# A change to a kernel

A Trainium2 kernel in raw Bass. Each change is traced through the code before it is run; then its result is given, and at the end why.

## The inputs

From the reference program:

~~~python
D_MODEL = 1024
BATCH = 1
SEQ = 512
DEPTH = 1
N_MEM = 256
GDN_HEADS = 8
GDN_DK = 128
GDN_DV = 128
GDN_KW = GDN_HEADS * GDN_DK
GDN_VW = GDN_HEADS * GDN_DV
SHORT_CONV = 4
CHUNK = 64
CONV_CH = D_MODEL
CONV_WIDTH = 31
XATTN_HEADS = 4
XATTN_HD = D_MODEL // XATTN_HEADS
D_FF = 2816
QKV_W = 2 * GDN_KW + GDN_VW
IN_SIZES = (QKV_W, GDN_VW, GDN_HEADS, GDN_HEADS, 2 * CONV_CH, 2 * D_MODEL)
IN_WIDTH = QKV_W + GDN_VW + 2 * GDN_HEADS + 2 * CONV_CH + 2 * D_MODEL
DN_ALPHA = (2 * DEPTH) ** 0.25
DN_BETA = (8 * DEPTH) ** -0.25
LN_EPS = 1e-5
RMS_EPS = 1e-6
_first_inputs = first_inputs
_narrow_inputs = first_inputs
HEAD_DIM = 64
RET_HEADS = 8
NSA_HEADS = 8
NSA_KV_HEADS = 2
NSA_GROUP = NSA_HEADS // NSA_KV_HEADS
D_RET = RET_HEADS * HEAD_DIM
D_NSA = NSA_HEADS * HEAD_DIM
D_MIX = D_RET + D_NSA
D_KV = NSA_KV_HEADS * HEAD_DIM
N_BRANCH = 3
RET_CHUNK = 128
ROPE_THETA = 10000.0
CMP_BLOCK = 32
CMP_STRIDE = 16
CMP_HIDDEN = 256
SLC_BLOCK = 64
SLC_TOPK = 16
EPS = 1e-6
def setup_inputs(seed=0):
    out = dict(first_inputs(seed))
    for name, value in second_inputs(seed + 1).items():
        if name != "x":
            out[name + "_2"] = value
    for name, value in third_inputs(seed + 2).items():
        if name != "x":
            out[name + "_3"] = value
    return out
def setup_inputs(seed=0):
    import zlib
    import numpy as np
    out = dict(_drawn_inputs(seed))
    spreads = {}
    factors = {'b_gate_3': 8.0}
    for name, (base, spread) in spreads.items():
        noise = np.random.default_rng([zlib.crc32(name.encode()), seed]).standard_normal(out[name].shape)
        drawn = base * np.exp(spread * noise) if base else spread * noise
        out[name] = __import__('jax').numpy.asarray(drawn.astype(out[name].dtype))
    for name, factor in factors.items():
        out[name] = (out[name] * factor).astype(out[name].dtype)
    return out
~~~

## The kernel

This version passes the check below. Parts that the changes do not touch are left out, as marked.

~~~python
import numpy as np
import concourse.bass as bass
from concourse import mybir
F32 = mybir.dt.float32
F32R = mybir.dt.float32r
ACT = mybir.ActivationFunctionType
ALU = mybir.AluOpType
AX = mybir.AxisListType
P = 128
T = 512
D = 1024
KC = D // P
NT = T // P
# ... lines 14 to 22 left out
CHUNK = 64
# ... lines 24 to 46 left out
FIRST_TILE, TILES = {}, {}
N_TILES = 0
for _name, _n in STREAM:
    FIRST_TILE[_name], TILES[_name] = N_TILES, _n
# ... lines 51 to 67 left out
class Signal:
    def __init__(self, sem):
        self.sem, self.base, self.pending, self.times = sem, 0, 0, 1
    def at(self, n):
        return n + self.base
    def n(self, by=1, times=1):
        self.pending += by * times
        return by
# ... lines 76 to 79 left out
        at = (nc.sbuf_base + 63) // 64 * 64
# ... lines 81 to 84 left out
        self.whi = place("weights_hi", [P, 2, 16, P], F32R, at + 2 * tile)
        self.wlo = place("weights_lo", [P, 2, 16, P], F32R, at + 4 * tile)
        at += 6 * tile
        self.xhi = place("x_hi", [P, KC, T], F32R, at)
        self.xlo = place("x_lo", [P, KC, T], F32R, at + KC * T * 4)
# ... lines 90 to 105 left out
        self.ps = nc.alloc_psum_tensor("psum", [P, 8, 512], F32)
    def s(self, name):
        if name not in self.signals:
            self.signals[name] = Signal(self.nc.alloc_semaphore(name))
        return self.signals[name]
# ... lines 111 to 120 left out
def span(names):
    names = [names] if isinstance(names, str) else names
    return FIRST_TILE[names[0]], sum(TILES[n] for n in names)
def tile_loop(eng, names, body, unroll=False, peeled=0):
    first, n = span(names)
    pairs = (n - peeled - 2) // 2
    done = peeled
    if pairs >= 2 and not unroll:
        with eng.Fori(0, pairs) as i:
            for j in range(2):
                g = first + peeled + j
                body(2 * i + (peeled + j), 2 * i + g, i + (g // 2 + 1), g % 2, pairs)
        done += 2 * pairs
    for t in range(done, n):
        g = first + t
        body(t, g, g // 2 + 1, g % 2, 1)
def stream_load(K, sp, name, between=None):
    raw_loaded, lo_ready = [K.s("raw_loaded_0"), K.s("raw_loaded_1")], K.s("lo_ready")
    def body(t, g, uses, slot, times):
        if between:
            between(sp, t)
        if isinstance(g, int) and g + 2 >= N_TILES:
            return
        sp.wait_ge(lo_ready.sem, g + 1)
        sp.dma_start(K.raw[:, slot, :, :], K.dram["stream"][bass.ds(g + 2, 1) if not isinstance(g, int)
                                                           else slice(g + 2, g + 3)].rearrange(
            "a p k n -> (a p) k n")).then_inc(raw_loaded[slot].sem, 16)
    tile_loop(sp, name, body, between is not None)
def split_hi(K, act, g, uses, slot, times):
    if isinstance(g, int) and g >= N_TILES:
        return
    act.wait_ge(K.s(f"raw_loaded_{slot}").sem, uses * 16)
    if not isinstance(g, int) or g >= 2:
        act.wait_ge(K.s("tile_done").sem, g - 1)
    K.nc.scalar.activation(K.whi[:, slot, :, :], K.raw[:, slot, :, :], ACT.Copy).then_inc(K.s("hi_ready").sem, 1)
def stream_split_lo(K, pool, name, after=None, ahead=False):
    def body(t, g, uses, slot, times):
        if after and t > 0:
            after(pool, t - 1)
        if isinstance(g, int) and g + 1 >= N_TILES:
            return
        pool.wait_ge(K.s("hi_ready").sem, g + 2)
        K.nc.gpsimd.tensor_tensor(K.wlo[:, 1 - slot, :, :], K.raw[:, 1 - slot, :, :],
                                  K.whi[:, 1 - slot, :, :].bitcast(F32),
                                  ALU.subtract).then_inc(K.s("lo_ready").sem, 1)
    if ahead == "half":
        split_lo_half(K, pool, span(name)[0] + 1, 1)
    tile_loop(pool, name, body, after is not None, int(bool(ahead)))
    if after:
        after(pool, span(name)[1] - 1)
def stream_act(K, act, name, evac=None, unroll=False, first=None, ahead=False):
    def body(t, g, uses, slot, times):
        if not (ahead and isinstance(t, int) and t == 0):
            split_hi(K, act, g + 1, uses + slot, 1 - slot, times)
        if first and isinstance(t, int) and t == 0:
            first()
        if evac:
            evac(t, g, slot, times)
    if ahead:
        body(0, span(name)[0], span(name)[0] // 2 + 1, span(name)[0] % 2, 1)
    tile_loop(act, name, body, unroll, int(bool(ahead)))
def stream_dve(K, dve, name, evac, unroll=False):
    tile_loop(dve, name, lambda t, g, uses, slot, times: evac(t, g, slot, times), unroll)
def three_products(K, out, whi, wlo, xhi, xlo, start, stop):
# ... lines 185 to 190 stand in the diff
    done = [K.s("first_done"), K.s("tile_done")]
    def body(t, g, uses, slot, times):
        pe.wait_ge(K.s("lo_ready").sem, g + 1)
        for j in range(2):
            pe.wait_ge(free[j].sem, free[j].at(t + (t0 - 1)))
            for k in range(KC):
                last = three_products(K, K.ps[:, 2 * slot + j, :n], K.whi[:, slot, 8 * j + k, :],
                                      K.wlo[:, slot, 8 * j + k, :], xhi[:, k, :n], xlo[:, k, :n],
                                      k == 0, k == KC - 1)
            last.then_inc(done[j].sem, 1)
            if mid and j == 0:
                mid(pe, t)
    if split:
        g = span(name)[0]
        slot = g % 2
        pe.wait_ge(K.s("lo_ready").sem, g + 1)
        for j in range(2):
            pe.wait_ge(free[j].sem, free[j].at(t0 - 1))
        for k in range(KC):
            if k == 0 and ready == "x_split":
                pe.wait_ge(K.s("x_hi_done").sem, K.s("x_hi_done").at(1))
                for j in range(2):
                    for n_, w in enumerate((K.whi, K.wlo)):
                        K.nc.tensor.matmul(K.ps[:, 2 * slot + j, :n], w[:, slot, 8 * j, :], xhi[:, 0, :n], start=n_ == 0, stop=False)
                pe.wait_ge(K.s(ready).sem, K.s(ready).at(1))
                for j in range(2):
                    K.nc.tensor.matmul(K.ps[:, 2 * slot + j, :n], K.whi[:, slot, 8 * j, :], xlo[:, 0, :n], start=False, stop=False)
                continue
            pe.wait_ge(K.s(ready).sem, K.s(ready).at(k + 1))
            for j in range(2):
                last = three_products(K, K.ps[:, 2 * slot + j, :n], K.whi[:, slot, 8 * j + k, :],
                                      K.wlo[:, slot, 8 * j + k, :], xhi[:, k, :n], xlo[:, k, :n],
                                      k == 0, k == KC - 1)
                if k == KC - 1:
                    last.then_inc(done[j].sem, 1)
    tile_loop(pe, name, body, peeled=peeled or int(split))
def wait_bank(K, eng, g, j):
    eng.wait_ge(K.s(("first_done", "tile_done")[j]).sem, g + 1)
def phase_start(K):
    nc, dram = K.nc, K.dram
    with nc.Block() as block:
        @block.sync
        def _(sp):
            for k, signal in ((0, K.s("reloaded")), (4, K.s("raw_loaded_0"))):
                sp.dma_start(K.raw[:, 0].rearrange("p (j k) n -> p j k n", k=KC)[:, :, k:k + 4, :],
                             dram["stream"][0].rearrange("p (j k) n -> p j k n", k=KC)[:, :, k:k + 4, :]).then_inc(signal.sem, signal.n(16) if k == 0 else 16)
# ... lines 237 to 242 left out
        def _(act):
            nc.scalar.nop().then_inc(K.s("bank_free_0").sem, K.s("bank_free_0").n(2))
        @block.vector
        def _(dve):
            nc.vector.nop().then_inc(K.s("bank_free_1").sem, K.s("bank_free_1").n(2))
    K.end_block()
class FirstSplit:
    def __init__(self, K):
        self.K = K
    def columns(self, tensor, k, n):
        return tensor[:, 0].rearrange("p (j k) n -> p j k n", k=KC)[:, :, k:k + n, :]
    def act(self, act):
        K, s = self.K, self.K.s
        act.wait_ge(s("reloaded").sem, s("reloaded").at(0))
        K.nc.scalar.activation(self.columns(K.whi, 0, 4), self.columns(K.raw, 0, 4), ACT.Copy).then_inc(s("half_hi").sem, s("half_hi").n())
        act.wait_ge(s("raw_loaded_0").sem, 16)
        K.nc.scalar.activation(self.columns(K.whi, 4, 4), self.columns(K.raw, 4, 4), ACT.Copy).then_inc(s("hi_ready").sem, 1)
        for c in range(2, KC):
# ... lines 261 to 264 left out
            K.nc.scalar.activation(K.xhi[:, c, :], K.A[:, c, :], ACT.Copy).then_inc(s("x_hi_act").sem, s("x_hi_act").n())
        split_hi(K, act, 1, 1, 1, 1)
    def pool(self, pool):
        K, s = self.K, self.K.s
        for k in range(0, KC, 2):
            pool.wait_ge((s("half_hi") if k < 4 else s("hi_ready")).sem, 1)
            K.nc.gpsimd.tensor_tensor(self.columns(K.wlo, k, 2), self.columns(K.raw, k, 2), self.columns(K.whi, k, 2).bitcast(F32),
                                      ALU.subtract).then_inc(s("norm_sum" if k < 6 else "lo_ready").sem, s("norm_sum").n() if k < 6 else 1)
    def dve(self, dve):
        dve.wait_ge(self.K.s("x_in_0").sem, 16)
        split_chunks(self.K, dve, 0, own=2)
    def pe(self, pe):
        K, s = self.K, self.K.s
        for j in range(2):
            pe.wait_ge(s(f"bank_free_{j}").sem, s(f"bank_free_{j}").at(-1))
        for k in range(KC):
            pe.wait_ge((s("half_hi") if k < 4 else s("hi_ready")).sem, 1)
            pe.wait_ge(s("x_split").sem, s("x_split").at(k + 1))
            for j in range(2):
                K.nc.tensor.matmul(K.ps[:, j, :], K.whi[:, 0, 8 * j + k, :], K.xhi[:, k, :], start=k == 0, stop=False)
                K.nc.tensor.matmul(K.ps[:, j, :], K.whi[:, 0, 8 * j + k, :], K.xlo[:, k, :], start=False, stop=False)
            pe.wait_ge(s("norm_sum" if k < 6 else "lo_ready").sem, k // 2 + 1 if k < 6 else 1)
            for j in range(2):
                last = K.nc.tensor.matmul(K.ps[:, j, :], K.wlo[:, 0, 8 * j + k, :], K.xhi[:, k, :], start=False, stop=k == KC - 1)
                if k == KC - 1:
                    last.then_inc(s(("first_done", "tile_done")[j]).sem, 1)
def split_ready(K, dve, c, unit, x, ready, n):
    hi, lo = x
    done, split = K.s("y_hi_done"), K.s("y_split")
    dve.wait_ge(ready.sem, ready.at(n))
    K.nc.vector.tensor_copy(hi[:, c, :], K.A[:, unit, :]).then_inc(done.sem, done.n())
    dve.wait_ge(done.sem, done.at(c + 1))
    K.nc.vector.tensor_tensor(lo[:, c, :], K.A[:, unit, :], hi[:, c, :].bitcast(F32), ALU.subtract).then_inc(
        split.sem, split.n())
def split_chunks(K, dve, unit, n=KC, width=T, x=None, own=KC):
    s, other = K.s("x_hi_done"), K.s("x_hi_act")
    xhi, xlo = x or (K.xhi, K.xlo)
    units = unit if isinstance(unit, list) else [unit + c for c in range(n)]
    for c in range(n + 1):
        if c < min(n, own):
            K.nc.vector.tensor_copy(xhi[:, c, :width], K.A[:, units[c], :width]).then_inc(s.sem, s.n())
        if c == 0:
            continue
        c -= 1
        if c < own:
            dve.wait_ge(s.sem, s.at(c + 1))
        else:
            dve.wait_ge(other.sem, other.at(c - own + 1))
        K.nc.vector.tensor_tensor(xlo[:, c, :width], K.A[:, units[c], :width],
                                  xhi[:, c, :width].bitcast(F32), ALU.subtract).then_inc(
            K.s("x_split").sem, K.s("x_split").n())
def cast_chunks(K, act, unit, own, width=T, x=None):
    s = K.s("x_hi_act")
    xhi, xlo = x or (K.xhi, K.xlo)
    units = unit if isinstance(unit, list) else [unit + c for c in range(KC)]
    for c in range(own, KC):
        K.nc.scalar.activation(xhi[:, c, :width], K.A[:, units[c], :width], ACT.Copy).then_inc(s.sem, s.n())
def phase_ffn_in(K, name, weight=0.5, norm=None):
    nc = K.nc
# ... lines 324 to 329 stand in the diff
            if isinstance(norm, FirstSplit):
                sp.dma_start(K.vecs[:, :], K.dram["vecs"]).then_inc(K.s("loaded").sem, 16)
                sp.dma_start(K.mats[:, :, :], K.dram["mats"]).then_inc(K.s("loaded").sem, 16)
                sp.dma_start(K.small[:, 0:320], K.dram["small"]).then_inc(K.s("loaded").sem, 16)
            stream_load(K, sp, name)
            if isinstance(norm, FirstSplit):
                sp.wait_ge(K.s("loaded").sem, 48)
        @block.gpsimd
        def _(pool):
            if norm:
                norm.pool(pool)
            stream_split_lo(K, pool, name, ahead=ahead)
        @block.tensor
# ... lines 343 to 357 stand in the diff
        def _(dve):
# ... lines 359 to 367 stand in the diff
                nc.vector.nop().then_inc(K.s("bank_free_1").sem, K.s("bank_free_1").n(1, times))
                at = bass.ds(t, 1) if not isinstance(t, int) else slice(t, t + 1)
                nc.vector.tensor_copy(K.hhi[:, at, :], h[:, slot:slot + 1, :]).then_inc(hhi_ready.sem, hhi_ready.n(1, times))
                dve.wait_ge(hhi_ready.sem, hhi_ready.at(t + 1))
                nc.vector.tensor_tensor(K.hlo[:, at, :], h[:, slot:slot + 1, :], K.hhi[:, at, :].bitcast(F32),
                                        ALU.subtract)
            stream_dve(K, dve, name, evac)
    K.end_block()
def phase_ffn_out(K, name):
    nc, s = K.nc, K.s
    first, n = FIRST_TILE[name], TILES[name]
    whole = n - 4
    norm = ShiftNorm(K, first + n - 1, lambda eng, c: eng.wait_ge(s("sum_taken").sem, s("sum_taken").at(c + 1)),
                     K.pair[:, 0:8, :], K.pair[:, 8:12, :], 0, whole)
    with nc.Block() as block:
        @block.sync
        def _(sp):
            stream_load(K, sp, name)
        @block.gpsimd
        def _(pool):
            stream_split_lo(K, pool, name, after=norm.pool_tile)
            norm.pool_last(pool)
        @block.scalar
        def _(act):
            stream_act(K, act, name, lambda t, g, slot, times: norm.act_tile(act, t), True)
            norm.act_last(act)
        @block.tensor
        def _(pe):
            def by_features(t, g, uses, slot, times):
                pe.wait_ge(K.s("lo_ready").sem, g + 1)
                for j in range(2):
                    f = bass.ds(2 * t + j, 1) if not isinstance(t, int) else slice(2 * t + j, 2 * t + j + 1)
                    for m in range(KC):
                        last = three_products(K, K.ps[:, m:m + 1, :], K.whi[:, slot, 8 * j + m, :],
                                              K.wlo[:, slot, 8 * j + m, :], K.hhi[:, f, :], K.hlo[:, f, :],
                                              isinstance(t, int) and t == 0 and j == 0, False)
                    last.then_inc(K.s(("first_done", "tile_done")[j]).sem, 1)
            def by_chunk(q, g, slot):
                pe.wait_ge(K.s("lo_ready").sem, g + 1)
                for j in range(2):
                    for k in range(8):
                        f = 2 * whole + k
                        last = three_products(K, K.ps[:, 2 * q + j, :], K.whi[:, slot, 8 * j + k, :], K.wlo[:, slot, 8 * j + k, :],
                                              K.hhi[:, f, :], K.hlo[:, f, :], False, k == 7)
                    last.then_inc(K.s(("first_done", "tile_done")[j]).sem, 1)
                    if j == 0:
                        norm.pe_mid(pe, q)
            by_features(0, first, 0, first % 2, 1)
            loops = (whole - 1) // 2
            with pe.Fori(0, loops) as i:
                for j in range(2):
                    by_features(2 * i + (1 + j), 2 * i + (first + 1 + j), 0, (first + 1 + j) % 2, loops)
            for t in range(1 + 2 * loops, whole):
                by_features(t, first + t, 0, (first + t) % 2, 1)
            for q in range(4):
                by_chunk(q, first + whole + q, (first + whole + q) % 2)
            norm.pe_last(pe)
        @block.vector
        def _(dve):
            for m in range(KC):
                wait_bank(K, dve, first + whole + m // 2, m % 2)
                norm.dve_ahead(dve, m)
                nc.vector.scalar_tensor_tensor(K.A[:, m, :], K.A[:, m, :], ALPHA, K.ps[:, m, :], ALU.mult,
                                               ALU.add).then_inc(s("sum_taken").sem, s("sum_taken").n())
# ... lines 432 to 434 left out
class ShiftNorm:
    MEAN, VAR, FACTOR, EARLY = 4, 5, 7, 2
    def __init__(self, K, last, wait_chunk, squares, scratch, shift_bank, t0=0, alpha=ALPHA):
        self.K, self.last, self.wait_chunk, self.squares, self.t0, self.alpha = K, last, wait_chunk, squares, t0, alpha
# ... lines 439 to 442 left out
    def centre(self, c, scale):
        s = self.K.s("centred")
        self.K.nc.vector.scalar_tensor_tensor(self.chunk(c), self.shift, -2.0 / scale, self.chunk(c), ALU.mult, ALU.add).then_inc(s.sem, s.n())
# ... lines 446 to 454 left out
    def dve_chunk(self, dve, c):
        K, s, v = self.K, self.K.s, self.K.nc.vector
# ... lines 457 to 459 left out
        if c == 1:
            self.wait_chunk(dve, 0)
            v.tensor_tensor(self.total, self.chunk(0), self.chunk(1), ALU.add).then_inc(s("shift_sum").sem, s("shift_sum").n())
        elif c < 4:
            dve.wait_ge(s("shift_sum").sem, s("shift_sum").at(c - 1))
            v.tensor_tensor(self.total, self.total, self.chunk(c), ALU.add).then_inc(s("shift_sum").sem, s("shift_sum").n())
# ... lines 466 to 469 left out
        if c in (5, 6):
# ... lines 471 to 473 left out
            v.tensor_tensor(self.moved, self.chunk(4) if c == 5 else self.moved, self.chunk(c), ALU.add).then_inc(
                s("moved_sum").sem, s("moved_sum").n())
    def dve_last(self, dve):
        K, s, v = self.K, self.K.s, self.K.nc.vector
# ... lines 478 to 488 left out
        K, s = self.K, self.K.s
# ... lines 490 to 494 left out
        K, s, mm = self.K, self.K.s, self.K.nc.tensor.matmul
# ... lines 496 to 520 left out
        K, s = self.K, self.K.s
# ... lines 522 to 524 left out
    def add_squares(self, pool, chunks):
        s = self.K.s
        for c in chunks:
# ... lines 528 to 530 left out
            self.K.nc.gpsimd.tensor_tensor(self.total_sq, self.squares[:, 0, :] if c == 1 else self.total_sq, self.squares[:, c, :],
                                           ALU.add).then_inc(s("square_sum").sem, s("square_sum").n())
# ... lines 533 to 539 left out
def split_hi_half(K, act, g, half):
    if g >= N_TILES:
        return
    slot, rows = g % 2, slice(8 * half, 8 * half + 8)
    if not half:
        act.wait_ge(K.s(f"raw_loaded_{slot}").sem, (g // 2 + 1) * 16)
        act.wait_ge(K.s("tile_done").sem, g - 1)
    ins = K.nc.scalar.activation(K.whi[:, slot, rows, :], K.raw[:, slot, rows, :], ACT.Copy)
    if half:
        ins.then_inc(K.s("hi_ready").sem, 1)
def hi_ahead(K, act, name):
    for half in range(2):
        split_hi_half(K, act, FIRST_TILE[name] + 1, half)
def lo_ahead(K, pool, name):
    for half in range(2):
        split_lo_half(K, pool, FIRST_TILE[name] + 1, half)
def split_lo_half(K, pool, g, half):
    if g >= N_TILES:
        return
    slot, rows = g % 2, slice(8 * half, 8 * half + 8)
    pool.wait_ge(K.s("hi_ready").sem, g + 1)
    ins = K.nc.gpsimd.tensor_tensor(K.wlo[:, slot, rows, :], K.raw[:, slot, rows, :], K.whi[:, slot, rows, :].bitcast(F32),
                                    ALU.subtract)
    if half:
        ins.then_inc(K.s("lo_ready").sem, 1)
class ShiftedAffine:
    def __init__(self, K, g, b, split=True, hi="x_hi_done", done="x_split"):
        self.hi, self.done = hi, done
        self.K, self.g, self.b, self.split = K, g, b, split
    def act(self, act, chunks=range(KC)):
        K, s = self.K, self.K.s
        for c in chunks:
            act.wait_ge(s("scaled").sem, s("scaled").at(c + 1))
            x, kw = K.A[:, c, :], {"bias": K.vec(self.b, c), "scale": K.vec(self.g, c)}
            if self.split:
                K.nc.scalar.activation(K.xhi[:, c, :], x, ACT.Identity, **kw).then_inc(s(self.hi).sem, s(self.hi).n())
            K.nc.scalar.activation(x, x, ACT.Identity, **kw).then_inc(s("normed").sem, s("normed").n())
    def dve(self, dve, same_block=False):
        K, s, v, early = self.K, self.K.s, self.K.nc.vector, ShiftNorm.EARLY
# ... lines 579 to 590 left out
    def pool(self, pool, chunks=range(KC)):
        K, s = self.K, self.K.s
        for c in chunks:
            pool.wait_ge(s(self.hi).sem, s(self.hi).at(c + 1))
            pool.wait_ge(s("normed").sem, s("normed").at(c + 1))
            K.nc.gpsimd.tensor_tensor(K.xlo[:, c, :], K.A[:, c, :], K.xhi[:, c, :].bitcast(F32), ALU.subtract).then_inc(
                s(self.done).sem, s(self.done).n())
class ConvNorm:
    MEAN, VAR, SHIFT, FACTOR = 4, 5, 6, 7
# ... lines 600 to 602 left out
        self.K = K
# ... lines 604 to 613 left out
        K, s, mm = self.K, self.K.s, self.K.nc.tensor.matmul
# ... lines 615 to 636 left out
        K, s = self.K, self.K.s
# ... lines 638 to 647 left out
        K, s = self.K, self.K.s
# ... lines 649 to 660 left out
    def act_gate(self, act):
        K, s = self.K, self.K.s
        g = FIRST_TILE["conv_out"] + 1
        act.wait_ge(s(f"raw_loaded_{g % 2}").sem, (g // 2 + 1) * 16)
        act.wait_ge(s("first_done").sem, g - 1)
        K.nc.scalar.activation(K.whi[:, g % 2, 0:8, :], K.raw[:, g % 2, 0:8, :], ACT.Copy).then_inc(
# ... lines 667 to 677 left out
    def add(self, pool, total, first, other, signal, c):
# ... lines 679 to 681 left out
        self.K.nc.gpsimd.tensor_tensor(total, first if c == 1 else total, other, ALU.add).then_inc(s.sem, s.n())
# ... lines 683 to 691 left out
        K, s = self.K, self.K.s
# ... lines 693 to 706 left out
        K, s, v = self.K, self.K.s, self.K.nc.vector
# ... lines 708 to 724 left out
def split_one(K, dve, c, unit, ready, n):
    dve.wait_ge(ready.sem, ready.at(n))
    K.nc.vector.tensor_copy(K.xhi[:, c, :], K.A[:, unit, :]).then_inc(K.s("x_hi_done").sem, K.s("x_hi_done").n())
def split_lows(K, pool, first_unit, also=None):
    for c in range(KC):
# ... lines 730 to 732 left out
        K.nc.gpsimd.tensor_tensor(K.xlo[:, c, :], K.A[:, first_unit + c, :], K.xhi[:, c, :].bitcast(F32),
                                  ALU.subtract).then_inc(K.s("x_split").sem, K.s("x_split").n())
class Affine:
    def __init__(self, K, src, g, b, func=ACT.Identity, split=True):
        self.K, self.src, self.g, self.b, self.func, self.split = K, src, g, b, func, split
    def act(self, act):
        K, s = self.K, self.K.s
        for c in range(KC):
# ... lines 741 to 743 left out
            K.nc.scalar.activation(K.xhi[:, c, :], x, self.func, bias=K.vec(self.b, c), scale=K.vec(self.g, c)).then_inc(
# ... lines 745 to 750 left out
        K, s = self.K, self.K.s
# ... lines 752 to 757 left out
def phase_stream(K, label, names, pe=None, act=None, dve=None, load=None, load_next=None, pe_last=None, presplit=None, presplit_to=None, width=T,
                 norm=None, beside=None, shift=None, ahead=False, between=None):
    with K.nc.Block() as block:
# ... lines 761 to 789 left out
        def _(act_):
            if norm:
                norm.act(act_)
            def evac(t, g, slot, times):
                if act:
                    act(act_, t, g, slot)
                if shift:
                    shift.act_tile(act_, t)
# ... lines 798 to 821 left out
def phase_glu(K):
    nc, s = K.nc, K.s
    sg = K.A[:, 48:50, :]
    def act(act, t, g, slot):
# ... lines 826 to 831 left out
        nc.scalar.activation(sg[:, slot, :], K.ps[:, 2 * slot + 1, :], ACT.Sigmoid).then_inc(s("sigmoid").sem, s("sigmoid").n())
    def dve(dve, t, g, slot):
# ... lines 834 to 838 left out
        nc.vector.nop().then_inc(*free_bank(K, 0))
        nc.vector.nop().then_inc(*free_bank(K, 1))
# ... lines 841 to 850 left out
def phase_projections(K):
# ... lines 852 to 854 left out
    norm = ConvNorm(K)
# ... lines 856 to 882 left out
    done, kept, squared = s("long_done"), s("long_kept"), s("squared")
# ... lines 884 to 898 left out
    def long_conv():
        latest = {}
        for n, (c, back) in enumerate(tap_order()):
            w, acc = K.vec("conv_w", 8 * (CONV_WIDTH - 1 - back) + c), accumulator(c)
            if back == 0:
# ... lines 904 to 907 left out
                if c < norm.AFTER:
                    ins = nc.vector.tensor_scalar(acc, K.A[:, 8 + c, :], w, K.vec("conv_b", c), ALU.mult, ALU.add)
                else:
                    nc.vector.wait_ge(s("shift_kept").sem, s("shift_kept").at(2))
                    ins = nc.vector.scalar_tensor_tensor(acc, K.A[:, 8 + c, :], w, K.ps[:, norm.SHIFT, :], ALU.mult, ALU.subtract)
            else:
                nc.vector.wait_ge(done.sem, done.at(latest[c]))
                ins = nc.vector.scalar_tensor_tensor(acc[:, back:], K.A[:, 8 + c, :T - back], w, acc[:, back:], ALU.mult, ALU.add)
            ins.then_inc(done.sem, done.n())
            latest[c] = n + 1
            yield
    def copy_conv(act, taps):
        while copy_conv.next < KC and order.index((copy_conv.next, CONV_WIDTH - 1)) < taps:
            c = copy_conv.next
            act.wait_ge(done.sem, done.at(order.index((c, CONV_WIDTH - 1)) + 1))
# ... lines 923 to 929 left out
    def dve(dve, t, g, slot):
        if t == 0:
            GdnGates(K).take(dve)
        if t < 12:
            short = s("short_done")
            for j in range(2):
# ... lines 936 to 940 left out
                for tap in range(SHORT_CONV - 1, -1, -1):
# ... lines 942 to 945 left out
                    else:
                        dve.wait_ge(short.sem, short.at(4 * c + back))
                        nc.vector.scalar_tensor_tensor(acc[:, back:], bank[:, :T - back], w, acc[:, back:],
                                                       ALU.mult, ALU.add).then_inc(short.sem, short.n())
                dve.wait_ge(short.sem, short.at(4 * c + 4))
                nc.vector.nop().then_inc(*free_bank(K, j))
        else:
            for j in range(2):
# ... lines 954 to 956 left out
                nc.vector.nop().then_inc(*free_bank(K, j))
# ... lines 958 to 960 left out
def phase_conv_out(K):
# ... lines 962 to 967 left out
    def dve(dve, t, g, slot):
        if t == 0:
            dve.wait_ge(s("reloaded").sem, s("reloaded").at(16))
        for j in range(2):
            c = 2 * t + j
            wait_bank(K, dve, g, j)
            nc.vector.scalar_tensor_tensor(K.A[:, 8 + c, :], K.ps[:, 2 * slot + j, :], K.vec("b_conv_out", c),
                                           K.A[:, c, :], ALU.add, ALU.mult).then_inc(*free_bank(K, j))
# ... lines 976 to 979 left out
class GdnGates:
    def __init__(self, K):
        self.K, self.by_token, self.a_in, self.b_in = K, K.ps[:, 6, 0:64], K.ps[:, 4, 0:32], K.ps[:, 4, 32:64]
    def f(self, at, n=32):
# ... lines 984 to 988 left out
    def link(self, dve, ins, n):
        step = self.K.s("gates_dve")
        ins.then_inc(step.sem, step.n())
        dve.wait_ge(step.sem, step.at(n))
    def take(self, dve):
        K = self.K
        K.nc.vector.tensor_copy(self.f(AB, 64), self.by_token).then_inc(K.s("ab_copied").sem, K.s("ab_copied").n())
    def pe_start(self, pe):
        K, s = self.K, self.K.s
# ... lines 998 to 1007 left out
        K, f, by_head, link, v = self.K, self.f, self.by_head, self.link, self.K.nc.vector
# ... lines 1009 to 1019 left out
        K, f, link, v = self.K, self.f, self.link, self.K.nc.vector
# ... lines 1021 to 1027 left out
    def act_first(self, act):
        K, f, a = self.K, self.f, self.K.nc.scalar
        done, dve_done = K.s("gates_act"), K.s("gates_dve")
        act.wait_ge(dve_done.sem, dve_done.at(3))
        a.activation(f(T1 + 32), f(T1 + 32), ACT.Exp).then_inc(done.sem, done.n())
        act.wait_ge(done.sem, done.at(1))
        a.activation(f(T1 + 64), f(T1 + 32), ACT.Ln, bias=K.eps(1.0)).then_inc(done.sem, done.n())
        a.activation(f(T1 + 96, 4), K.vec("a_log", 0, 4), ACT.Exp).then_inc(done.sem, done.n())
        a.activation(f(BETA), self.b_in, ACT.Sigmoid).then_inc(done.sem, done.n())
    def act_last(self, act):
        K, f, a = self.K, self.f, self.K.nc.scalar
        done, dve_done = K.s("gates_act"), K.s("gates_dve")
        act.wait_ge(dve_done.sem, dve_done.at(7))
        a.activation(f(BG), f(GC), ACT.Exp).then_inc(done.sem, done.n())
        act.wait_ge(dve_done.sem, dve_done.at(8))
        a.activation(f(KD), f(KD), ACT.Exp).then_inc(done.sem, done.n())
    def pe_last(self, pe):
        K = self.K
# ... lines 1046 to 1049 left out
def phase_head_norm(K, label, items, scratch, eps=RMS_EPS, after=None, store=False, source=None):
# ... lines 1051 to 1111 left out
def phase_gdn_matrices(K):
# ... lines 1113 to 1118 left out
    with nc.Block() as block:
# ... lines 1120 to 1133 left out
        def _(dve):
            def masked(h):
                dve.wait_ge(s("mat_sum").sem, s("mat_sum").at(h + 1))
                nc.vector.tensor_tensor(tiles_of(w(DEC, h)), tiles_of(K.ps[:, 4 * (h % 2), :]), over_tiles(K.mat("chunk_neg")),
                                        ALU.add).then_inc(s("mat_dec").sem, s("mat_dec").n())
# ... lines 1139 to 1339 left out
def phase_gdn_scan(K):
# ... lines 1341 to 1351 left out
    def half(x, side):
        at = P * (items[x][0] % NT) + CHUNK * side
        return slice(at, at + CHUNK)
# ... lines 1355 to 1357 left out
        at = 2 * P * k + P * side
# ... lines 1359 to 1362 left out
    TURNED = [0, 1, 4, 5, 6, 7]
    with nc.Block() as blk:
        @blk.vector
        def _(dve):
            nc.vector.memset(W[:, 4:6, :], 0.0).then_inc(s("scan_zero").sem, s("scan_zero").n())
            def correct(x):
# ... lines 1369 to 1373 left out
                nc.vector.tensor_tensor(W[:, g, 0:2 * P].rearrange("p (k n) -> p k n", n=P), values,
                                        K.ps[:, g, 0:2 * P].rearrange("p (k n) -> p k n", n=P),
                                        ALU.add).then_inc(s("scan_vc").sem, s("scan_vc").n())
            correct(0)
            for x, (n, g) in enumerate(items):
# ... lines 1379 to 1381 left out
                nc.vector.tensor_tensor(by_head(state(n + 1, g)), by_head(W[:, 2 + g, :]), kv, ALU.add).then_inc(
# ... lines 1383 to 1386 left out
            for y, u in enumerate(finish):
                heads, tokens = u - u % 2, slice(NT * CHUNK * (u % 2), NT * CHUNK * (u % 2) + NT * CHUNK)
                dve.wait_ge(s("scan_turned").sem, s("scan_turned").at(y + 1))
                turned = K.ps[:, TURNED[y % 6], :].rearrange("p (i s c) -> p s i c", s=2, c=CHUNK)
# ... lines 1391 to 1396 left out
        def _(pool):
            pool.wait_ge(s("scan_zero").sem, s("scan_zero").at(1))
            for x, (n, g) in enumerate(items):
                if x >= 2:
                    pool.wait_ge(s("scan_state").sem, s("scan_state").at(x - 1))
                gate = last_gate[:, 2 * g:2 * g + 2, n // NT, n % NT, :].unsqueeze(3).broadcast_to([P, 2, 2, P])
                nc.gpsimd.tensor_tensor(by_head(W[:, 2 + g, :]), by_head(state(n, g)), gate, ALU.mult).then_inc(
# ... lines 1404 to 1476 left out
def phase_mix_memory(K):
# ... lines 1478 to 1481 left out
    memory = K.mem_hi, K.mem_lo
    norm = ShiftedAffine(K, "ln2_g", "ln2_b", hi="q_hi_done", done="q_split")
    shift = ShiftNorm(K, FIRST_TILE["mix_out"] + 3, lambda eng, c: eng.wait_ge(s(f"bank_free_{c % 2}").sem, s(f"bank_free_{c % 2}").at(c // 2 + 5)),
# ... lines 1485 to 1533 left out
    def dve(dve, t, g, slot):
        if t == 0:
            dve.wait_ge(s("reloaded").sem, s("reloaded").at(16))
            dve.wait_ge(s("x_split").sem, s("x_split").at(KC))
# ... lines 1538 to 1543 left out
        for j in range(2):
            wait_bank(K, dve, g, j)
            if t >= 4:
                c = 2 * (t - 4) + j
                shift.dve_ahead(dve, c)
                nc.vector.scalar_tensor_tensor(K.A[:, c, :], K.A[:, c, :], ALPHA, K.ps[:, 2 * slot + j, :], ALU.mult,
                                               ALU.add).then_inc(*free_bank(K, j))
# ... lines 1551 to 1558 left out
            nc.vector.tensor_tensor(K.A[:, 8 + c, :], K.A[:, 8 + c, :], K.A[:, 16 + c, :], ALU.add).then_inc(
# ... lines 1560 to 1583 left out
def phase_xo(K):
    nc, s = K.nc, K.s
    shift = ShiftNorm(K, FIRST_TILE["xo"] + 3, lambda eng, c: eng.wait_ge(s(f"bank_free_{c % 2}").sem, s(f"bank_free_{c % 2}").at(c // 2 + 1)),
                      K.A[:, 16:24, :], K.A[:, 24:28, :], 6)
    def dve(dve, t, g, slot):
        for j in range(2):
# ... lines 1590 to 1592 left out
            nc.vector.scalar_tensor_tensor(K.A[:, c, :], K.A[:, c, :], ALPHA, K.ps[:, 2 * slot + j, :], ALU.mult,
                                           ALU.add).then_inc(*free_bank(K, j))
# ... lines 1595 to 1606 left out
def stream_pe_tokens(K, pe, names, n_tok=NT, t0=0, x=None):
    xhi, xlo = x or (K.xhi, K.xlo)
    free = [K.s("bank_free_0"), K.s("bank_free_1")]
    done = [K.s("first_done"), K.s("tile_done")]
    def body(t, g, uses, slot, times):
        pe.wait_ge(K.s("lo_ready").sem, g + 1)
        whi = K.whi[:, slot, :, :].rearrange("p (j k) n -> p k j n", k=KC)
        wlo = K.wlo[:, slot, :, :].rearrange("p (j k) n -> p k j n", k=KC)
        for j in range(2):
            pe.wait_ge(free[j].sem, free[j].at(t + (t0 - 1)))
            for b in range(n_tok // 2):
                tok = slice(P * (n_tok // 2 * j + b), P * (n_tok // 2 * j + b) + P)
                out = K.ps[:, 2 * slot + j, 256 * b:256 * b + 256].rearrange("p (j n) -> p j n", n=P)
                for k in range(KC):
                    hi, lo = xhi[:, k, tok], xlo[:, k, tok]
                    K.nc.tensor.matmul(out, hi, whi[:, k], start=k == 0, stop=False)
                    K.nc.tensor.matmul(out, hi, wlo[:, k], start=False, stop=False)
                    last = K.nc.tensor.matmul(out, lo, whi[:, k], start=False, stop=k == KC - 1)
            last.then_inc(done[j].sem, 1)
    tile_loop(pe, names, body)
NMAX, SUMS, RSUM = 704, 708, 712
def phase_attention(K, label, heads, p_unit, pt_unit, load=None):
# ... lines 1629 to 1638 left out
    def turned(y, mt):
# ... lines 1640 to 1647 left out
    with nc.Block() as block:
# ... lines 1649 to 1653 left out
        def _(pe):
# ... lines 1655 to 1671 left out
            def product(y):
# ... lines 1673 to 1679 left out
                for o, (rows, _) in enumerate(head["out"]):
                    for m, w in bl:
                        first = P * m if br(y)["causal"] else 0
# ... lines 1683 to 1696 left out
        def _(dve):
            def before(x):
# ... lines 1699 to 1701 left out
                if br(y)["bias"]:
# ... lines 1703 to 1706 left out
                    nc.vector.tensor_tensor(out, out, bias, ALU.add).then_inc(s("att_bias").sem, s("att_bias").n())
# ... lines 1708 to 1710 left out
            def after(x):
# ... lines 1712 to 1717 left out
                if br(y)["gate"]:
                    nc.vector.tensor_tensor(col(RSUM, x), col(RSUM, x), br(y)["gate"](i), ALU.mult).then_inc(step.sem, step.n())
# ... lines 1720 to 1783 left out
class FillTiles:
    BANK = 7
    STEPS = 2
    def __init__(self, K, name, slots, take_half, gate_half=None, gate_after=2, next_name=None):
        self.next_name = next_name
        self.K, self.name, self.take_half, self.gate_half = K, name, take_half, gate_half
        self.first, self.halves = FIRST_TILE[name], 2 * TILES[name]
# ... lines 1791 to 1801 left out
        K, s = self.K, self.K.s
        for piece, slot in enumerate(self.slots):
# ... lines 1804 to 1809 left out
                    pe.wait_ge(s("lo_ready").sem, g + 1)
# ... lines 1811 to 1816 left out
                last.then_inc(s(("first_done", "tile_done")[j]).sem, 1)
    def take(self, act, x):
        K, s = self.K, self.K.s
# ... lines 1820 to 1829 left out
    def gate(self, dve, x):
# ... lines 1831 to 1836 left out
def phase_attention_pairs(K, label, pairs, p_unit, pt_unit, load=None, fill=None, x_back=False, whole_units=None):
# ... lines 1838 to 1875 left out
        at = p_unit[1] + 2 * (x % 3)
        return p_unit[0][:, at:at + 2, :]
    def turned(x):
        if is_whole(x):
            return A[:, whole_units[items[x][0] % 2]:whole_units[items[x][0] % 2] + 2, :]
        at = pt_unit[1][x % 2]
# ... lines 1882 to 2011 left out
                    then(nc.vector.tensor_tensor(pair, pair, br(x)["gate"], ALU.mult))
# ... lines 2013 to 2019 left out
                    nc.vector.tensor_tensor(cols(PRSUM, x), cols(PRSUM, x), br(x)["gate"](i), ALU.mult).then_inc(step.sem, step.n())
# ... lines 2021 to 2032 left out
                    last = nc.vector.tensor_tensor(out, bank, pairs[c]["times"], ALU.mult)
# ... lines 2034 to 2092 left out
def copy_evac(K, unit_of, scale=1.0, func=ACT.Copy, bias=None):
# ... lines 2094 to 2152 left out
        self.K, self.items, self.sq, self.rstd, self.bank = K, items, sq, rstd, bank
    def act(self, act):
        K, s, a, n = self.K, self.K.s, self.K.nc.scalar, len(self.items)
# ... lines 2156 to 2169 left out
        K, s = self.K, self.K.s
# ... lines 2171 to 2176 left out
        K, s = self.K, self.K.s
# ... lines 2178 to 2181 left out
def phase_rope(K, label, chunks, matrix, cos, sin, scratch, load=None, rows=P, copies=None, norms=None):
# ... lines 2183 to 2255 left out
        self.K = K
    def act(self, act):
        K, s = self.K, self.K.s
# ... lines 2259 to 2262 left out
        K, s = self.K, self.K.s
# ... lines 2264 to 2316 left out
    at = 0
# ... lines 2318 to 2332 left out
        at = (W2K, W2V)[kind] + HD * m
        return K.small[:, at:at + HD]
    def hid(kind, m, g):
        at = HID + 128 * kind + 64 * m + 32 * g
# ... lines 2337 to 2497 left out
def block2(K):
# ... lines 2499 to 2514 left out
    def gate(b, c):
# ... lines 2516 to 2603 left out
            pe.wait_ge(K.s("lo_ready").sem, g + 1)
# ... lines 2605 to 2610 left out
                        pe.wait_ge(K.s("x_split").sem, K.s("x_split").at(c + 1))
# ... lines 2612 to 2614 left out
                    last.then_inc(K.s(("first_done", "tile_done")[m // 2]).sem, 1)
# ... lines 2616 to 2619 left out
            dve.wait_ge(s("x_split").sem, s("x_split").at(KC))
# ... lines 2621 to 2720 left out
    K = Kernel(nc, dram)
# ... lines 2722 to 2730 left out
    last = ShiftedAffine(K, "ln2_g_3", "ln2_b_3", split=False)
# ... lines 2732 to 2813 left out
    for name, half, off, group in (("rope64", 32, 0, 64), ("rope32", 8, 0, 16)):
# ... lines 2815 to 2889 left out
~~~

## The check

Each version is built for the chip and then run in the instruction-level simulator with its race detector on. The run must end, and the outputs must be finite and agree with the reference within bounds. A version can fail by a data race, a semaphore race, a deadlock, NaN or inf, wrong values, a read of memory that it has not written, or a refusal by the build. The simulator fills memory that was never written with NaN and refuses most reads of bytes that still belong to an earlier tile.

## Change 1, to the kernel above

~~~diff
--- before.py
+++ after.py
@@ -185,6 +185,39 @@
     K.nc.tensor.matmul(out, whi, xhi, start=start, stop=False)
     K.nc.tensor.matmul(out, whi, xlo, start=False, stop=False)
     return K.nc.tensor.matmul(out, wlo, xhi, start=False, stop=stop)
+UPPER = {0: (5, 6), 1: (4, 7)}
+ROWS = (slice(0, P // 2), slice(P // 2, P))
+def three_products_by_rows(K, lower, upper, whi, wlo, xhi, xlo, start, stop):
+    for w, x, first, last in ((whi, xhi, start, False), (whi, xlo, False, False), (wlo, xhi, False, stop)):
+        for out, rows in ((lower, ROWS[0]), (upper, ROWS[1])):
+            ins = K.nc.tensor.matmul(out, w[rows], x[rows], start=first, stop=last)
+    return ins
+def pair_pe(K, pe, name, t0=0, split=False, turned=0):
+    free = [K.s("bank_free_0"), K.s("bank_free_1")]
+    done = [K.s("first_done"), K.s("tile_done")]
+    def half(slot, j, k):
+        return three_products_by_rows(K, K.ps[:, 2 * slot + j, :], K.ps[:, UPPER[slot ^ turned][j], :], K.whi[:, slot, 8 * j + k, :],
+                                      K.wlo[:, slot, 8 * j + k, :], K.xhi[:, k, :], K.xlo[:, k, :], k == 0, k == KC - 1)
+    def body(t, g, uses, slot, times):
+        pe.wait_ge(K.s("lo_ready").sem, g + 1)
+        for j in range(2):
+            pe.wait_ge(free[j].sem, free[j].at(t + (t0 - 1)))
+            for k in range(KC):
+                last = half(slot, j, k)
+            last.then_inc(done[j].sem, 1)
+    if split:
+        g = span(name)[0]
+        slot = g % 2
+        pe.wait_ge(K.s("lo_ready").sem, g + 1)
+        for j in range(2):
+            pe.wait_ge(free[j].sem, free[j].at(t0 - 1))
+        for k in range(KC):
+            pe.wait_ge(K.s("x_split").sem, K.s("x_split").at(k + 1))
+            for j in range(2):
+                last = half(slot, j, k)
+                if k == KC - 1:
+                    last.then_inc(done[j].sem, 1)
+    tile_loop(pe, name, body, peeled=1)
 def stream_pe(K, pe, name, n=T, t0=0, split=False, x=None, ready="x_split", mid=None, peeled=0):
     xhi, xlo = x or (K.xhi, K.xlo)
     free = [K.s("bank_free_0"), K.s("bank_free_1")]
@@ -324,6 +357,9 @@
     ahead = "half" if isinstance(norm, ShiftedAffine) else False
     silu, h_ready, hhi_ready = K.s("silu_ready"), K.s("h_ready"), K.s("h_hi_ready")
     sg, h = K.A[:, 52:54, :], K.A[:, 54:56, :]
+    turned = FIRST_TILE[name] % 2
+    first_tile = isinstance(norm, FirstSplit)
+    gate_sum, gate_moved, up_moved, up_sum = K.s("gate_sum"), K.s("gate_moved"), K.s("up_moved"), K.s("up_sum")
     with nc.Block() as block:
         @block.sync
         def _(sp):
@@ -343,15 +379,15 @@
         def _(pe):
             if isinstance(norm, FirstSplit):
                 norm.pe(pe)
-                stream_pe(K, pe, name, peeled=1)
+                pair_pe(K, pe, name, turned=turned)
             else:
-                stream_pe(K, pe, name, split=norm is not None)
+                pair_pe(K, pe, name, split=True, turned=turned)
         @block.scalar
         def _(act):
             if norm:
                 norm.act(act)
             def evac(t, g, slot, times):
-                wait_bank(K, act, g, 0)
+                act.wait_ge(gate_sum.sem, gate_sum.at(t + 1))
                 nc.scalar.activation(sg[:, slot, :], K.ps[:, 2 * slot, :], ACT.Silu).then_inc(silu.sem, silu.n(1, times))
             stream_act(K, act, name, evac, ahead=ahead or isinstance(norm, FirstSplit))
         @block.vector
@@ -359,9 +395,24 @@
             if norm:
                 norm.dve(dve)
             def evac(t, g, slot, times):
+                whole = first_tile and isinstance(t, int) and t == 0
+                gate, up = (K.ps[:, 2 * slot + j, :] for j in range(2))
+                gate_upper, up_upper = (K.ps[:, UPPER[slot ^ turned][j], :] for j in range(2))
+                wait_bank(K, dve, g, 0)
+                if whole:
+                    nc.vector.nop().then_inc(gate_sum.sem, gate_sum.n(1, times))
+                else:
+                    nc.vector.tensor_copy(sg[:, slot, :], gate_upper).then_inc(gate_moved.sem, gate_moved.n(1, times))
+                    dve.wait_ge(gate_moved.sem, gate_moved.at(t + (0 if first_tile else 1)))
+                    nc.vector.tensor_tensor(gate, gate, sg[:, slot, :], ALU.add).then_inc(gate_sum.sem, gate_sum.n(1, times))
                 wait_bank(K, dve, g, 1)
+                if not whole:
+                    nc.vector.tensor_copy(h[:, slot, :], up_upper).then_inc(up_moved.sem, up_moved.n(1, times))
+                    dve.wait_ge(up_moved.sem, up_moved.at(t + (0 if first_tile else 1)))
+                    nc.vector.tensor_tensor(up, up, h[:, slot, :], ALU.add).then_inc(up_sum.sem, up_sum.n(1, times))
+                    dve.wait_ge(up_sum.sem, up_sum.at(t + (0 if first_tile else 1)))
                 dve.wait_ge(silu.sem, silu.at(t + 1))
-                nc.vector.scalar_tensor_tensor(h[:, slot, :], sg[:, slot, :], weight, K.ps[:, 2 * slot + 1, :],
+                nc.vector.scalar_tensor_tensor(h[:, slot, :], sg[:, slot, :], weight, up,
                                                ALU.mult, ALU.mult).then_inc(h_ready.sem, h_ready.n(1, times))
                 dve.wait_ge(h_ready.sem, h_ready.at(t + 1))
                 nc.vector.nop().then_inc(K.s("bank_free_0").sem, K.s("bank_free_0").n(1, times))
~~~

### Trace

1. Hunks in order.
 - Hunk 1 adds `UPPER`, `ROWS`, `three_products_by_rows` and `pair_pe`. Each product becomes a rows 0-63 matmul into bank `2 * slot + j` and a rows 64-127 matmul into bank `UPPER[slot ^ turned][j]` (5, 6 or 4, 7).
 - Hunk 2 adds `turned`, `first_tile` and four signals: `gate_sum`, `gate_moved`, `up_moved`, `up_sum`.
 - Hunk 3 makes PE call `pair_pe`, and makes ACT wait on `gate_sum` where it waited on `first_done`.
 - Hunk 4 makes the DVE evacuation copy the upper bank into `sg` or `h`, add it into the lower bank, and then form `h`. There is an exception named `whole` for the first tile under `FirstSplit`.

2. Are the row-tiled matmuls legal? `w[rows]` and `x[rows]` are 64 partitions starting at 0 or 64, both operands on the same rows. The output is 128 partitions by 512 fp32, one bank. The Trainium skill's PSUM page says two row tiles may not write one bank at the same time. Here lower and upper go to different banks: with `turned` 0, 0/5 and 1/6 for one parity, 2/4 and 3/7 for the other. Each bank takes writes from one row tile within a tile of the stream, and its first matmul has start at k == 0 for both halves. `stop` is passed to the third pair. The accumulation groups are complete.

3. Does the single increment cover both halves? `ins` is the upper matmul of the third product, the last in issue order. The tensor engine page states that matmuls complete in program order, so `last.then_inc(done[j].sem, 1)` covers the lower one too.

4. PE counts. `phase_start` gives each `bank_free` two increments, so the base is 2 for the first ffn_in. Tile t waits for `at(t - 1)`, that is t + 1, and tile t-2's release makes the count 2 + (t-1) = t + 1. Tile 1 waits 2, tile 2 waits 3, tile 21 waits 22. Each upper bank is read by DVE before the release nops, and `h_ready` stands before those nops. Upper bank 5 is reused two tiles later, under the same release. The counts balance.

5. Who else uses banks 4 to 7 here? `ShiftNorm` has `MEAN, VAR, FACTOR = 4, 5, 7`. In the later ffn_in the split first tile has `slot ^ turned` = 0, so it writes 5 and 6, and tile 1 writes 4 and 7. PE reaches tile 1 after all eight `x_split` waits, which follow the scaling of all chunks. The body of `ShiftedAffine.dve` is left out, so its exact reads of bank 7 cannot be seen. The use of `turned` fits that ordering.

6. What runs for tile 0 of the first phase? PE calls `norm.pe(pe)`, which is `FirstSplit.pe`. It writes `K.ps[:, j, :]`, banks 0 and 1 only, with full 128-row products. Then `pair_pe` runs with `peeled=1` from tile 1. So for tile 0 there is nothing in upper banks 5 and 6, and DVE must take its `whole` branch.

7. Does DVE take that branch? `whole = first_tile and isinstance(t, int) and t == 0`. The evacuation is driven by `stream_dve(K, dve, name, evac)`, which calls `tile_loop(dve, name, ..., unroll)` with `peeled` left at 0 and `unroll` False. D_FF = 2816 is 22 feature chunks, each with gate and up, so n = 22 if one tile carries both, as `2 * slot` and `2 * slot + 1` show. `pairs` = (22 - 0 - 2) // 2 = 10, at least 2, so the loop is `eng.Fori(0, 10)`, and the body gets `2 * i + (0 + j)`. That t is a register expression, not an int. At trip i = 0, j = 0, t has runtime value 0 but `isinstance(t, int)` is False. Therefore `whole` is False. The remaining int values are 20 and 21, so `whole` is never True in any traced body. ACT does peel its first tile through `ahead`, but that does not peel DVE.

8. Follow tile 0 on DVE. The base g is 0, slot 0, `turned` 0 for this first stream name (its tiles start at `FirstSplit`'s slot 0). `wait_bank(K, dve, g, 0)` passes once `first_done` is 1. Then `nc.vector.tensor_copy(sg[:, slot, :], gate_upper)` reads bank `UPPER[0][0]` = 5. What has written bank 5? `phase_start` prints only DMAs and nops, and a DMA cannot reach PSUM. `FirstSplit.pe` writes banks 0 and 1. `pair_pe` tile 1 has slot 1 and uses banks 2, 3, 4, 7. Tile 2 would write bank 5, but it waits for `bank_free_0` at 3, which DVE gives only after this very tile. So on every schedule bank 5 holds no written data when read. The same holds for bank 6 in the up copy.

9. The next lines. `dve.wait_ge(gate_moved.sem, gate_moved.at(t + (0 if first_tile else 1)))` was counted for a skipped tile 0. Since tile 0 does increment, tile t has t + 1 increments but the wait asks for t. At t = 0 it asks for 0, at t = 10 for 10 of 11, at t = 21 for 21 of 22. The following `tensor_tensor` reads `sg[:, slot, :]` that the copy just before it is writing, with no wait. The vector engine page says the drain does not make a same-engine read after write safe. That is a data race in every tile of this phase. The `up_moved` and `up_sum` waits are short by one in the same way, so `scalar_tensor_tensor` may read `up` before the add lands, unless the silu wait happens to cover it by time only.

10. The later ffn_in has `first_tile` False, and its waits use t + 1. `gate_moved` at t + 1, `gate_sum` at t + 1 for ACT, and `up_sum` at t + 1 agree with one increment per tile. No fault appears there.

11. Remaining places in the evacuation. Each added `tensor_tensor` has one PSUM input and one SBUF input, which is legal, and writes fp32. The copy into `sg` at tile t + 2 follows tile t's `h_ready` wait, so its reader is done. ACT's read of the gate bank follows `gate_sum`. DVE then touches only banks 1 or 3 and the upper ones, so no bank is shared with ACT.

12. Weighing. Two faults come from the same cause, the unpeeled DVE loop: the read of never-written bank 5 at tile 0, certain on every schedule, and the unordered copy-then-add. The read belongs to the copy, which is issued and executes before the add that races. It should be met first, as a read of unwritten memory. If the simulator lets the NaN through the copy, the race at the following add, or the NaN itself, would be reported instead.

Verdict before the run: it reads memory that it has not written, or goes out of bounds (chance of passing: 3 in 100).

### Result

The version read memory that it had not written, or went out of bounds.

~~~text
RuntimeError: Attempt to read data for psum tensor psum (id: 1) accessed memory that's uninitialized
~~~

## Trying a fix

Steps 7 and 8 found it: the unpeeled `tile_loop` makes tile 0's `t` a register expression, so `whole` is False and the copy reads unwritten bank 5 of `psum`, the tensor in the message. Peeling DVE's tile 0 also mends step 9's short counts.

~~~diff
--- before.py
+++ after.py
@@ -423,5 +423,7 @@
                 nc.vector.tensor_tensor(K.hlo[:, at, :], h[:, slot:slot + 1, :], K.hhi[:, at, :].bitcast(F32),
                                         ALU.subtract)
-            stream_dve(K, dve, name, evac)
+            if first_tile:
+                evac(0, span(name)[0], span(name)[0] % 2, 1)
+            tile_loop(dve, name, lambda t, g, uses, slot, times: evac(t, g, slot, times), peeled=int(first_tile))
     K.end_block()
 def phase_ffn_out(K, name):
~~~

Tile 0 now has the int `t` 0, so DVE skips both copies and gives `gate_sum` its first increment by the nop. From tile 1 on, `gate_moved`, `up_moved` and `up_sum` stand at `t` when waited for, and `gate_sum` at `t + 1`. With 22 tiles, nine pairs and three single tiles follow. The remaining risk is the later phase, where left-out norm lines may still read banks 5 or 6 while PE writes them. Chance of passing: 77 in 100.

The patched version passed the check.

The run confirms that tile 0 no longer reads an unwritten bank and that the shorter loop's counts hold in the simulator; the patched version was not run on a chip. The 22 tiles of the forecast rest on the left-out `STREAM`. The pass met no fault over banks 5 and 6 in the later phase. The patch cures the fault and keeps the whole change; tile 0 merely stands outside the loop.

## Why change 1 failed

The rule comes from the simulator's check, which refuses most reads of PSUM that nothing has written. Before the change, the evacuation read banks `2 * slot` and `2 * slot + 1` alone, which `FirstSplit.pe` fills for tile 0, so it did not matter whether DVE's `t` was an int.

A chip would be harmed too (not run): the Trainium skill's PSUM page says PSUM keeps what the previous kernel left, and tile 0 would add those leftovers to its gate and up sums. Only all-zero contents, as the first kernel in a fresh process finds them, would hide it.

The trace in hindsight. The trace's forecast was right. Step 7 decided it, and step 8 followed it to the read; both hold.

Step 7's n rests on a left-out `STREAM`, though any n of at least 6 gives the same. Step 5 left bank 7 in `ShiftedAffine.dve` open; the patched version's pass met no fault there.

The second fault, step 9's waits short by one, is real in the code but was not reported. The patched version lacks it: tile 0 makes no increment on `gate_moved`, `up_moved` or `up_sum`, so tile t waits for t of t.

To carry over. When a loop body special-cases its first tile with `isinstance(t, int) and t == 0`, check for each engine that its own loop call gives that tile an int `t`, by peeling it or by unrolling the loop. Then recount the waits whose offset assumes the tile was skipped.
